# A change to a kernel

A Trainium2 kernel in Tile for eight cores. Each change is traced through the code before it is run; then its result is given, and at the end why.

## The inputs

From the reference program:

~~~python
D_MODEL = 1024
BATCH = 1
SEQ = 512
DEPTH = 1
D_A = 1024
CONV_A = 3
D_B = 1024
CONV_B = 31
D_C = 1024
N_HEADS_C = 8
HEAD_C = D_C // N_HEADS_C
CHUNK = 128
N_BRANCH = 3
SPLITS = (D_A, 2 * D_A, 3 * D_A, 3 * D_A + D_B, 3 * D_A + 2 * D_B, 3 * D_A + 2 * D_B + 2 * D_C)
D_IN = 3 * D_A + 2 * D_B + 2 * D_C + N_BRANCH * D_MODEL
N_GROUPS_MOE = 4
EXPERTS_PER_GROUP = 8
N_EXPERTS = N_GROUPS_MOE * EXPERTS_PER_GROUP
TOP_K = 2
D_FF_EXPERT = 512
MOE_BLOCK = 128
RMS_EPS = 1e-6
LN_EPS = 1e-5
kernel_name = "hybrid_conv_gmlp_hmoe_encoder"
_drawn_inputs = setup_float32
def setup_float32(seed: int = 0) -> dict:
    key = jax.random.key(0)
    ks = jax.random.split(key, 26)
    def nrm(k, shape, scale):
        return jax.random.normal(k, shape, jnp.float32) * scale
    def gain(k, shape):
        return 1.0 + 0.02 * jax.random.normal(k, shape, jnp.float32)
    L, D = DEPTH, D_MODEL
    return {
        "x": nrm(ks[0], (BATCH, SEQ, D), 1.0),
        "norm_mix": gain(ks[1], (L, D)),
        "w_in": nrm(ks[2], (L, D, D_IN), D ** -0.5),
        "conv_a": nrm(ks[3], (L, CONV_A, D_A), CONV_A ** -0.5),
        "w_a_out": nrm(ks[4], (L, D_A, D), D_A ** -0.5),
        "conv_b": nrm(ks[5], (L, CONV_B, D_B), CONV_B ** -0.5),
        "ln_b_g": gain(ks[6], (L, D_B)),
        "ln_b_b": nrm(ks[7], (L, D_B), 0.02),
        "w_b_out": nrm(ks[8], (L, D_B, D), D_B ** -0.5),
        "ln_c_g": gain(ks[9], (L, D_C)),
        "ln_c_b": nrm(ks[10], (L, D_C), 0.02),
        "w_s": nrm(ks[11], (L, N_HEADS_C, CHUNK, CHUNK), CHUNK ** -0.5),
        "b_s": gain(ks[12], (L, N_HEADS_C, CHUNK)),
        "w_c_out": nrm(ks[13], (L, D_C, D), D_C ** -0.5),
        "w_o": nrm(ks[14], (L, D, D), D ** -0.5),
        "norm_ffn": gain(ks[15], (L, D)),
        "w_group": nrm(ks[16], (L, D, N_GROUPS_MOE), D ** -0.5),
        "b_group": nrm(ks[17], (L, N_GROUPS_MOE), 0.01),
        "w_router": nrm(ks[18], (L, D, N_EXPERTS), D ** -0.5),
        "b_router": nrm(ks[19], (L, N_EXPERTS), 0.01),
        "w1": nrm(ks[20], (L, N_EXPERTS, D, D_FF_EXPERT), D ** -0.5),
        "w3": nrm(ks[21], (L, N_EXPERTS, D, D_FF_EXPERT), D ** -0.5),
        "w2": nrm(ks[22], (L, N_EXPERTS, D_FF_EXPERT, D), D_FF_EXPERT ** -0.5),
        "norm_final": gain(ks[23], (D,)),
    }
def setup_float32(seed=0):
    import zlib
    import numpy as np
    out = dict(_drawn_inputs(seed))
    spreads = {}
    factors = {'ln_b_g': 14.351,
     'ln_b_b': 16.005,
     'ln_c_g': 17.052,
     'ln_c_b': 17.515,
     'b_s': 16.673,
     'b_group': 23.65,
     'b_router': 19.996,
     'norm_final': 8.436,
     'norm_ffn': 4.401}
    for name, (base, spread) in spreads.items():
        noise = np.random.default_rng([zlib.crc32(name.encode()), seed]).standard_normal(out[name].shape)
        drawn = base * np.exp(spread * noise) if base else spread * noise
        out[name] = __import__('jax').numpy.asarray(drawn.astype(out[name].dtype))
    for name, factor in factors.items():
        out[name] = (out[name] * factor).astype(out[name].dtype)
    return out
def setup_inputs():
    return {k: jnp.asarray(v).astype(jnp.bfloat16) for k, v in setup_float32(0).items()}
~~~

## The kernel

This version passes the check below.

~~~python
import concourse.bass as bass
import concourse.tile as tile
from concourse import mybir
DT = mybir.dt
F32, F32R, BF16, F16, U32 = DT.float32, DT.float32r, DT.bfloat16, DT.float16, DT.uint32
AF = mybir.ActivationFunctionType
ALU = mybir.AluOpType
AX = mybir.AxisListType
PSUM = bass.MemoryType.PSUM
GROUPS = [list(range(8))]
D = 1024
T = 512
FF = 512
NCH = 4
CORES = ("core_a", "core_b", "hbm")
def input_shard_spec():
    return {
        "conv_a": (None, None, CORES),
        "conv_b": (None, None, CORES),
        "w_a_out": (None, None, CORES),
        "w_b_out": (None, None, CORES),
        "w_c_out": (None, None, CORES),
        "w_o": (None, None, CORES),
        "ln_b_g": (None, CORES),
        "ln_b_b": (None, CORES),
        "ln_c_g": (None, CORES),
        "ln_c_b": (None, CORES),
        "w_s": (None, CORES, None, None),
        "b_s": (None, CORES, None),
        "w_group": (None, CORES, None),
        "w_router": (None, CORES, None),
    }
def kernel(tc, ins, outs):
    nc = tc.nc
    out = outs[0]
    pools = []
    def pool(**kw):
        p = tc.tile_pool(**kw)
        pools.append(p)
        return p.__enter__()
    const = pool(name="const", bufs=1)
    scr = pool(name="scr", bufs=1)
    ps = pool(name="ps", bufs=8, space=PSUM)
    dram = pool(name="dram", bufs=1, space=bass.MemoryType.DRAM)
    KB = 1024
    OFS = dict(xt=0, hs=8, ZC=0, ZA=8, ZB=16, hT=24, diag=40, LG=0, Y=0, OF=8, X2s=16, MT=24, X2=32,
               xe0=88, xe1=90, ye0=92, ye1=94)
    for i, n in enumerate(("v", "u", "val", "gate", "xa", "ca", "ba", "ga", "gc", "gb")):
        OFS["w_" + n] = 56 + 4 * i
    for g in (2, 3):
        for i, n in enumerate(("w1", "w3", "w2")):
            OFS[f"{n}_{g}"] = 40 + 24 * (g - 2) + 8 * i
    WOF = dict(v=0, val=2, sg=4, u=6, zc=2, zt=8, vn=10, gt=0, xa=4, t0=10, zn=2, sh=4, th=0, t_ga=12, t_gc=14,
               t_gb=16, macc=6, tmp=8, x2T=10, S=12, zp=18, tp=20.25, yc_in=22.5, ya_in=23.5, yb_in=24.5, m16=25.5,
               x2b=26.5, of=27.5, sa0=0, sa1=2, ac0=4, ac1=5, iota=28.5)
    wk = pool(name="wk", bufs=1)
    def wt(shape, dtype, name):
        return wk.tile(shape, dtype, name=name, offset=int(WOF[name] * KB))
    ov = pool(name="ov", bufs=1)
    def big(shape, dtype, name):
        return ov.tile(shape, dtype, name=name, offset=OFS[name] * KB)
    def bank(shape, dtype=F32):
        return ps.tile(shape, dtype, tag="bank", name="bank")
    pid = nc.sync.partition_id()
    pid_v = nc.vector.partition_id()
    ctx = nc.allow_non_contiguous_dma(reason="small per-channel vectors")
    ctx.__enter__()
    xt = big([128, NCH, D], BF16, "xt")
    xin = ins["x"][0].rearrange("(c p) d -> p c d", p=128)
    for c in range(NCH):
        nc.sync.dma_start(out=xt[:, c, :], in_=xin[:, c, :])
    def colvec(name, src, n=1):
        t = const.tile([128, n], BF16, name=name + "_b")
        nc.sync.dma_start(out=t[:], in_=src)
        f = const.tile([128, n], F32, name=name)
        nc.vector.tensor_copy(out=f[:], in_=t[:])
        return f
    gmix = colvec("gmix", ins["norm_mix"][0].rearrange("(k p) -> p k", p=128), 8)
    BL = dict(xa=0, ba=1, ca=2, val=3, gate=4, u=5, v=6, ga=7, gb=8, gc=9)
    ORDER = ["v", "u", "val", "gate", "xa", "ca", "ba", "ga", "gc", "gb"]
    w_in = ins["w_in"][0].rearrange("(k p) n -> p k n", p=128)
    wraw = {}
    wst = pool(name="wst", bufs=2)
    wr = {}
    for nme in ORDER:
        w = wst.tile([128, 8, 128], BF16, name="wraw", tag="wraw")
        nc.sync.dma_start(out=w[:], in_=w_in[:, :, bass.ds(pid * 128 + BL[nme] * 1024, 128)])
        r = big([128, 8, 128], F32R, "w_" + nme)
        nc.gpsimd.tensor_copy(out=r[:], in_=w[:])
        wr[nme] = r
        if nme == "gate":
            cb = colvec("cb", ins["conv_b"][0].rearrange("k c -> c k"), 31)
            ca_w = colvec("ca_w", ins["conv_a"][0].rearrange("k c -> c k"), 3)
            wsb = const.tile([128, 128], BF16, name="wsb")
            nc.sync.dma_start(out=wsb[:], in_=ins["w_s"][0, 0])
            lcg = colvec("lcg", ins["ln_c_g"].rearrange("o c -> c o"))
            lcb_row = const.tile([1, 128], BF16, name="lcb_row")
            nc.sync.dma_start(out=lcb_row[:], in_=ins["ln_c_b"][:, :])
            bs_row = const.tile([1, 128], BF16, name="bs_row")
            nc.sync.dma_start(out=bs_row[:], in_=ins["b_s"][0])
            lbg = colvec("lbg", ins["ln_b_g"].rearrange("o c -> c o"))
            lbb = colvec("lbb", ins["ln_b_b"].rearrange("o c -> c o"))
    xs = const.tile([128, NCH, 128], BF16, name="xs")
    nc.sync.dma_start(out=xs[:], in_=xin[:, :, bass.ds(pid * 128, 128)])
    wo = {}
    for nme in ("w_a_out", "w_c_out", "w_b_out", "w_o"):
        t = const.tile([128, 8, 128], BF16, name=nme)
        nc.sync.dma_start(out=t[:], in_=ins[nme][0].rearrange("(k p) n -> p k n", p=128))
        wo[nme] = t
    gffn = colvec("gffn", ins["norm_ffn"][0].rearrange("(k p) -> p k", p=128), 8)
    gffn_s = colvec("gffn_s", ins["norm_ffn"][0, bass.ds(pid * 128, 128)].rearrange("(p o) -> p o", o=1))
    wgr_b = const.tile([128, 36], BF16, name="wgr_b")
    nc.sync.dma_start(out=wgr_b[:, 0:4], in_=ins["w_group"][0])
    nc.sync.dma_start(out=wgr_b[:, 4:36], in_=ins["w_router"][0])
    bias_b = const.tile([128, 36], BF16, name="bias_b")
    nc.sync.dma_start(out=bias_b[:, 0:4], in_=ins["b_group"].to_broadcast((128, 4)) if False else ins["b_group"][0].partition_broadcast(128))
    nc.sync.dma_start(out=bias_b[:, 4:36], in_=ins["b_router"][0].partition_broadcast(128))
    gfin_b = const.tile([128, 512], BF16, name="gfin_b")
    for h in range(2):
        nc.sync.dma_start(out=gfin_b[h * 64:(h + 1) * 64, :],
                          in_=ins["norm_final"][h * 512:(h + 1) * 512].partition_broadcast(64))
    w1 = ins["w1"][0].rearrange("e (k p) f -> e p k f", p=128)
    w3 = ins["w3"][0].rearrange("e (k p) f -> e p k f", p=128)
    w2 = ins["w2"][0].rearrange("e (k p) f -> e p k f", p=128)
    W1, W3, W2 = [], [], []
    ew = pool(name="ew", bufs=1)
    def load_expert(g, after=None):
        et = (lambda s, n: ew.tile(s, BF16, name=n)) if g < 2 else (lambda s, n: big(s, BF16, n))
        a = et([128, 8, FF], f"w1_{g}")
        b = et([128, 8, FF], f"w3_{g}")
        c = et([128, 4, D], f"w2_{g}")
        if after is not None:
            for t in (a, b, c):
                nc.vector.tensor_copy(out=t[:, 0, 0:1], in_=after)
        nc.sync.dma_start(out=a[:], in_=w1[bass.ds(pid + 8 * g, 1)].rearrange("o p k f -> (o p) k f"))
        nc.sync.dma_start(out=b[:], in_=w3[bass.ds(pid + 8 * g, 1)].rearrange("o p k f -> (o p) k f"))
        nc.sync.dma_start(out=c[:], in_=w2[bass.ds(pid + 8 * g, 1)].rearrange("o p k f -> (o p) k f"))
        W1.append(a)
        W3.append(b)
        W2.append(c)
    identf = const.tile([128, 128], F32, name="identf")
    nc.gpsimd.memset(identf[:], 1.0)
    nc.gpsimd.affine_select(out=identf[:], in_=identf[:], pattern=[[-1, 128]], compare_op=ALU.is_equal,
                            fill=0.0, base=0, channel_multiplier=1)
    ident2 = const.tile([128, 128], BF16, name="ident2")
    nc.vector.tensor_scalar_mul(out=ident2[:], in0=identf[:], scalar1=2.0)
    identb = const.tile([128, 128], BF16, name="identb")
    nc.vector.tensor_copy(out=identb[:], in_=identf[:])
    onesb = const.tile([128, 128], BF16, name="onesb")
    nc.gpsimd.memset(onesb[:], 1.0)
    upper = const.tile([128, 128], BF16, name="upper")
    nc.gpsimd.affine_select(out=upper[:], in_=onesb[:], pattern=[[1, 128]], compare_op=ALU.is_gt,
                            fill=0.0, base=0, channel_multiplier=-1)
    iota = wt([128, 512], F16, "iota")
    nc.gpsimd.iota(out=iota[:], pattern=[[1, 512]], base=0, channel_multiplier=0,
                   allow_small_or_imprecise_dtypes=True)
    meta = const.tile([128, NCH, 3], F16, name="meta")
    nc.gpsimd.iota(out=meta[:, :, 0], pattern=[[128, NCH]], base=0, channel_multiplier=1,
                   allow_small_or_imprecise_dtypes=True)
    nc.gpsimd.memset(meta[:, :, 2], 1.0)
    ybuf = dram.tile([T, D], BF16, name="ybuf")
    zero = scr.tile([128, D], BF16, name="zero")
    nc.gpsimd.memset(zero[:], 0.0)
    nhalf = const.tile([128, NCH], F32, name="nhalf")
    nc.gpsimd.memset(nhalf[:], -0.5)
    def inv_sqrt(dst, src):
        nc.gpsimd.tensor_tensor(out=dst, in0=src, in1=nhalf[:, 0:src.shape[1]], op=ALU.pow)
    ss = const.tile([128, NCH], F32, name="ss")
    rs = const.tile([128, NCH], F32, name="rs")
    hs = big([128, NCH, D], F32, "hs")
    for c in range(NCH):
        junk = scr.tile([128, D], BF16, name="junk", tag="junk")
        nc.scalar.activation(out=junk[:], in_=xt[:, c, :], func=AF.Square, accum_out=ss[:, c:c + 1])
        nc.vector.tensor_scalar(out=rs[:, c:c + 1], in0=ss[:, c:c + 1], scalar1=1.0 / D, scalar2=1e-6,
                                op0=ALU.mult, op1=ALU.add)
        inv_sqrt(rs[:, c:c + 1], rs[:, c:c + 1])
        nc.vector.tensor_scalar_mul(out=hs[:, c, :], in0=xt[:, c, :], scalar1=rs[:, c:c + 1])
    hT = big([128, 8, T], F32R, "hT")
    for k in range(8):
        p = bank([128, T])
        for c in range(NCH):
            nc.tensor.transpose(p[:, c * 128:(c + 1) * 128], hs[:, c, k * 128:(k + 1) * 128], identf[:])
        if k % 2 == 0:
            nc.vector.tensor_scalar_mul(out=hT[:, k, :], in0=p[:], scalar1=gmix[:, k:k + 1])
        else:
            nc.scalar.activation(out=hT[:, k, :], in_=p[:], func=AF.Copy, scale=gmix[:, k:k + 1])
    diag = big([128, 31, 128], F32R, "diag")
    for k in range(31):
        nc.vector.tensor_scalar(out=diag[:, k, :], in0=identf[:], scalar1=cb[:, k:k + 1], scalar2=0.5,
                                op0=ALU.mult, op1=ALU.mult)
    wsT = const.tile([128, 128], F32R, name="wsT")
    p = bank([128, 128], BF16)
    nc.tensor.transpose(p[:], wsb[:], identb[:])
    nc.vector.tensor_copy(out=wsT[:], in_=p[:])
    wsTb = const.tile([128, 128], BF16, name="wsTb")
    nc.vector.tensor_copy(out=wsTb[:], in_=p[:])
    lcb_all = const.tile([128, 128], BF16, name="lcb_all")
    p = bank([128, 128])
    nc.tensor.matmul(p[:], lhsT=onesb[0:1, :], rhs=lcb_row[:], start=True, stop=True)
    nc.vector.tensor_copy(out=lcb_all[:], in_=p[:])
    rct = const.tile([128, 128], F32, name="rct")
    p = bank([128, 128])
    nc.tensor.matmul(p[:], lhsT=lcb_all[:], rhs=wsTb[:], start=True, stop=False)
    nc.tensor.matmul(p[:], lhsT=onesb[0:1, :], rhs=bs_row[:], start=False, stop=True)
    nc.vector.tensor_copy(out=rct[:], in_=p[:])
    hbg = const.tile([128, 1], F32, name="hbg")
    nc.vector.tensor_scalar_mul(out=hbg[:], in0=lbg[:], scalar1=0.5)
    hbb = const.tile([128, 1], F32, name="hbb")
    nc.vector.tensor_scalar_mul(out=hbb[:], in0=lbb[:], scalar1=0.5)
    gw = const.tile([128, 36], F32, name="gw")
    nc.vector.tensor_scalar_mul(out=gw[:], in0=wgr_b[:], scalar1=gffn_s[:])
    biasf = const.tile([128, 36], F32, name="biasf")
    nc.vector.tensor_copy(out=biasf[:], in_=bias_b[:])
    for c in range(NCH):
        nc.sync.dma_start(out=ybuf[c * 128:(c + 1) * 128, :], in_=zero[:])
    def proj(nme):
        p = bank([128, T])
        for k in range(8):
            nc.tensor.matmul(p[:], lhsT=wr[nme][:, k, :], rhs=hT[:, k, :], start=k == 0, stop=k == 7)
        return p
    def allgather(dst, src, pat):
        with tc.collective(replica_groups=GROUPS, shared_outs=[dst], sems=1) as cc:
            (recv,) = cc.sems
            inc = cc.remote_dma_broadcast_einops(dst, src, remote_sem=recv, repeat=pat)
            cc.wait_inc(recv, inc, acquire=[dst])
    def ln_stats(src3, nme):
        st = const.tile([128, 2 * NCH], F32, name=nme + "_st")
        sq = scr.tile([128, NCH, 128], F32, name="sq", tag="sq")
        nc.vector.tensor_reduce(out=st[:, 0:NCH], in_=src3, axis=AX.X, op=ALU.add)
        nc.scalar.activation(out=sq[:], in_=src3, func=AF.Square)
        nc.vector.tensor_reduce(out=st[:, NCH:], in_=sq[:], axis=AX.X, op=ALU.add)
        sa = const.tile([128, 8, 2 * NCH], F32, name=nme + "_sa")
        allgather(sa[:], st[:], "R p f -> S p R f")
        sm = const.tile([128, 2 * NCH], F32, name=nme + "_sm")
        nc.vector.tensor_reduce(out=sm[:], in_=sa[:].rearrange("p r f -> p f r"), axis=AX.X, op=ALU.add)
        mv = const.tile([128, 2 * NCH], F32, name=nme + "_mv")
        nc.vector.tensor_scalar_mul(out=mv[:], in0=sm[:], scalar1=1.0 / D)
        m2 = const.tile([128, NCH], F32, name=nme + "_m2")
        nc.vector.tensor_mul(out=m2[:], in0=mv[:, 0:NCH], in1=mv[:, 0:NCH])
        rstd = const.tile([128, NCH], F32, name=nme + "_rstd")
        nc.vector.tensor_sub(out=rstd[:], in0=mv[:, NCH:], in1=m2[:])
        nc.vector.tensor_scalar(out=rstd[:], in0=rstd[:], scalar1=0.0, scalar2=1e-5, op0=ALU.max, op1=ALU.add)
        inv_sqrt(rstd[:], rstd[:])
        return mv, rstd
    pv = bank([128, NCH, 128])
    for c in range(NCH):
        for k in range(8):
            nc.tensor.matmul(pv[:, c, :], lhsT=hT[:, k, c * 128:(c + 1) * 128], rhs=wr["v"][:, k, :],
                             start=k == 0, stop=k == 7)
    v = wt([128, NCH, 128], F32, "v")
    nc.scalar.activation(out=v[:], in_=pv[:], func=AF.Gelu_apprx_tanh)
    vm, vr = ln_stats(v[:], "lc")
    p = proj("val")
    val = wt([128, T], F32, "val")
    nc.vector.tensor_copy(out=val[:], in_=p[:])
    p = proj("gate")
    sg = wt([128, T], F32, "sg")
    nc.scalar.activation(out=sg[:], in_=p[:], func=AF.Tanh, scale=0.5)
    zp = wt([128, T + 32], F32R, "zp")
    nc.gpsimd.memset(zp[:, 0:16].bitcast(F32), 0.0)
    nc.gpsimd.memset(zp[:, 16 + T:].bitcast(F32), 0.0)
    nc.vector.scalar_tensor_tensor(out=zp[:, 16:16 + T], in0=sg[:], scalar=1.0, in1=val[:], op0=ALU.add, op1=ALU.mult)
    p = proj("u")
    u = wt([128, T], F32, "u")
    nc.scalar.activation(out=u[:], in_=p[:], func=AF.Gelu_apprx_tanh)
    pz = bank([128, T])
    for k in range(31):
        nc.tensor.matmul(pz[:], lhsT=diag[:, k, :], rhs=zp[:, 1 + k:1 + k + T], start=k == 0, stop=k == 30)
    zc = wt([128, T], F32, "zc")
    nc.scalar.activation(out=zc[:], in_=pz[:], func=AF.Copy)
    pzt = bank([128, NCH, 128])
    for c in range(NCH):
        nc.tensor.transpose(pzt[:, c, :], zc[:, c * 128:(c + 1) * 128], identf[:])
    zt = wt([128, NCH, 128], F32, "zt")
    nc.vector.tensor_copy(out=zt[:], in_=pzt[:])
    zm, zr = ln_stats(zt[:], "lb")
    vn = wt([128, NCH, 128], F32R, "vn")
    for c in range(NCH):
        nc.vector.tensor_scalar(out=vn[:, c, :], in0=v[:, c, :], scalar1=vm[:, c:c + 1], scalar2=vr[:, c:c + 1],
                                op0=ALU.subtract, op1=ALU.mult)
    pc = bank([128, NCH, 128])
    for c in range(NCH):
        nc.tensor.matmul(pc[:, c, :], lhsT=vn[:, c, :], rhs=wsT[:], start=True, stop=True)
    gt = wt([128, NCH, 128], F32, "gt")
    nc.vector.scalar_tensor_tensor(out=gt[:], in0=pc[:], scalar=lcg[:], in1=rct[:].unsqueeze(1).to_broadcast((128, NCH, 128)),
                                   op0=ALU.mult, op1=ALU.add)
    yc_in = wt([128, T], F16, "yc_in")
    nc.vector.tensor_mul(out=yc_in[:], in0=gt[:].rearrange("p c f -> p (c f)"), in1=u[:])
    ZC = big([128, 8, T], F16, "ZC")
    allgather(ZC[:], yc_in[:], "R p f -> S p R f")
    load_expert(0, yc_in[:, 0:1])
    load_expert(1, yc_in[:, 0:1])
    p = proj("xa")
    xa = wt([128, T], F32, "xa")
    nc.scalar.activation(out=xa[:], in_=p[:], func=AF.Copy)
    p = proj("ca")
    tp = wt([128, T + 2], F32, "tp")
    nc.gpsimd.memset(tp[:, 0:1], 0.0)
    nc.gpsimd.memset(tp[:, T + 1:], 0.0)
    nc.vector.tensor_mul(out=tp[:, 1:1 + T], in0=p[:], in1=xa[:])
    t0 = wt([128, T], F32, "t0")
    nc.vector.tensor_scalar_mul(out=t0[:], in0=tp[:, 0:T], scalar1=ca_w[:, 0:1])
    for k in (1, 2):
        nc.vector.scalar_tensor_tensor(out=t0[:], in0=tp[:, k:k + T], scalar=ca_w[:, k:k + 1], in1=t0[:],
                                       op0=ALU.mult, op1=ALU.add)
    p = proj("ba")
    ya_in = wt([128, T], F16, "ya_in")
    nc.vector.tensor_mul(out=ya_in[:], in0=p[:], in1=t0[:])
    ZA = big([128, 8, T], F16, "ZA")
    allgather(ZA[:], ya_in[:], "R p f -> S p R f")
    zn = wt([128, NCH, 128], F32, "zn")
    for c in range(NCH):
        nc.vector.tensor_scalar(out=zn[:, c, :], in0=zt[:, c, :], scalar1=zm[:, c:c + 1], scalar2=zr[:, c:c + 1],
                                op0=ALU.subtract, op1=ALU.mult)
    pzn = bank([128, T])
    for c in range(NCH):
        nc.tensor.transpose(pzn[:, c * 128:(c + 1) * 128], zn[:, c, :], identf[:])
    sh = wt([128, T], F32, "sh")
    th = wt([128, T], F32, "th")
    nc.scalar.activation(out=sh[:], in_=pzn[:], func=AF.Identity, scale=hbg[:], bias=hbb[:])
    nc.scalar.activation(out=th[:], in_=pzn[:], func=AF.Tanh, scale=hbg[:], bias=hbb[:])
    yb_in = wt([128, T], F16, "yb_in")
    nc.vector.scalar_tensor_tensor(out=yb_in[:], in0=th[:], scalar=1.0, in1=sh[:], op0=ALU.add, op1=ALU.mult)
    ZB = big([128, 8, T], F16, "ZB")
    allgather(ZB[:], yb_in[:], "R p f -> S p R f")
    G = {}
    for nme in ("ga", "gc", "gb"):
        p = proj(nme)
        t = wt([128, T], F32, "t_" + nme)
        nc.scalar.activation(out=t[:], in_=p[:], func=AF.Tanh, scale=0.5)
        G[nme] = t
    macc = wt([128, T], F32, "macc")
    tmp = wt([128, T], F32, "tmp")
    m16 = wt([128, T], F16, "m16")
    for i, (Z, wn, gn) in enumerate(((ZC, "w_c_out", "gc"), (ZA, "w_a_out", "ga"), (ZB, "w_b_out", "gb"))):
        p = bank([128, T])
        for r in range(8):
            nc.tensor.matmul(p[:], lhsT=wo[wn][:, r, :], rhs=Z[:, r, :], start=r == 0, stop=r == 7)
        dst = macc if i == 0 else tmp
        nc.vector.scalar_tensor_tensor(out=dst[:], in0=G[gn][:], scalar=1.0, in1=p[:], op0=ALU.add, op1=ALU.mult)
        if i:
            nc.vector.tensor_add(out=(macc if i == 1 else m16)[:], in0=macc[:], in1=tmp[:])
    MT = big([128, 8, T], F16, "MT")
    allgather(MT[:], m16[:], "R p f -> S p R f")
    px = bank([128, T])
    for c in range(NCH):
        nc.tensor.matmul(px[:, c * 128:(c + 1) * 128], lhsT=xs[:, c, :], rhs=ident2[:], start=c == 0, stop=False,
                         skip_group_check=True)
    for r in range(8):
        nc.tensor.matmul(px[:], lhsT=wo["w_o"][:, r, :], rhs=MT[:, r, :], start=False, stop=r == 7,
                         skip_group_check=True)
    x2T = wt([128, T], F32, "x2T")
    nc.scalar.activation(out=x2T[:], in_=px[:], func=AF.Copy, scale=0.5)
    pl = bank([128, NCH, 36])
    for c in range(NCH):
        nc.tensor.matmul(pl[:, c, :], lhsT=x2T[:, c * 128:(c + 1) * 128], rhs=gw[:], start=True, stop=True)
    pt = bank([128, NCH, 128])
    for c in range(NCH):
        nc.tensor.transpose(pt[:, c, :], x2T[:, c * 128:(c + 1) * 128], identf[:])
    lg = const.tile([128, NCH, 37], F32, name="lg")
    nc.vector.tensor_copy(out=lg[:, :, 0:36], in_=pl[:])
    x2b = wt([128, NCH, 128], BF16, "x2b")
    nc.scalar.activation(out=x2b[:], in_=pt[:], func=AF.Copy)
    x2q = scr.tile([128, NCH, 128], F32, name="sq", tag="sq")
    nc.scalar.activation(out=x2q[:], in_=pt[:], func=AF.Square)
    nc.vector.tensor_reduce(out=lg[:, :, 36], in_=x2q[:], axis=AX.X, op=ALU.add)
    LG = big([128, 8, NCH, 37], F32, "LG")
    X2 = big([128, 8, NCH, 128], BF16, "X2")
    with tc.collective(replica_groups=GROUPS, shared_outs=[LG[:], X2[:]], sems=2) as cc:
        r0, r1 = cc.sems
        inc = cc.remote_dma_broadcast_einops(LG[:], lg[:], remote_sem=r0, repeat="R p c f -> S p R c f")
        inc1 = cc.remote_dma_broadcast_einops(X2[:], x2b[:], remote_sem=r1, repeat="R p c f -> S p R c f")
        cc.wait_inc(r0, inc, acquire=[LG[:]])
        cc.wait_inc(r1, inc1, acquire=[X2[:]])
    load_expert(2, X2[:, 7, 0, 0:1])
    load_expert(3, X2[:, 7, 0, 0:1])
    L = const.tile([128, NCH, 37], F32, name="L")
    nc.vector.tensor_reduce(out=L[:], in_=LG[:].rearrange("p r c f -> p c f r"), axis=AX.X, op=ALU.add)
    rt = const.tile([128, NCH], F32, name="rt")
    nc.vector.tensor_scalar(out=rt[:], in0=L[:, :, 36], scalar1=1.0 / D, scalar2=1e-6, op0=ALU.mult, op1=ALU.add)
    inv_sqrt(rt[:], rt[:])
    lo = const.tile([128, NCH, 36], F32, name="lo")
    nc.vector.tensor_mul(out=lo[:], in0=L[:, :, 0:36], in1=rt[:].unsqueeze(2).to_broadcast((128, NCH, 36)))
    nc.vector.tensor_add(out=lo[:], in0=lo[:], in1=biasf[:].unsqueeze(1).to_broadcast((128, NCH, 36)))
    gm = const.tile([128, NCH], F32, name="gm")
    nc.vector.reduce_max(out=gm[:], in_=lo[:, :, 0:4], axis=AX.X)
    gd = const.tile([128, NCH, 4], F32, name="gd")
    nc.vector.tensor_sub(out=gd[:], in0=lo[:, :, 0:4], in1=gm[:].unsqueeze(2).to_broadcast((128, NCH, 4)))
    oh = const.tile([128, NCH, 4], F32, name="oh")
    nc.vector.tensor_scalar(out=oh[:], in0=gd[:], scalar1=0.0, scalar2=None, op0=ALU.is_equal)
    ge = const.tile([128, NCH, 4], F32, name="ge")
    nc.scalar.activation(out=ge[:], in_=gd[:], func=AF.Exp)
    gsum = const.tile([128, NCH], F32, name="gsum")
    nc.vector.tensor_reduce(out=gsum[:], in_=ge[:], axis=AX.X, op=ALU.add)
    e4 = const.tile([128, NCH, 4, 8], F32, name="e4")
    nc.vector.tensor_mul(out=e4[:], in0=lo[:, :, 4:36].rearrange("p c (g e) -> p c g e", g=4),
                         in1=oh[:].unsqueeze(3).to_broadcast((128, NCH, 4, 8)))
    el = const.tile([128, NCH, 8], F32, name="el")
    nc.vector.tensor_reduce(out=el[:], in_=e4[:].rearrange("p c g e -> p c e g"), axis=AX.X, op=ALU.add)
    m1 = const.tile([128, NCH], F32, name="m1")
    nc.vector.reduce_max(out=m1[:], in_=el[:], axis=AX.X)
    is1 = const.tile([128, NCH, 8], F32, name="is1")
    nc.vector.tensor_tensor(out=is1[:], in0=el[:], in1=m1[:].unsqueeze(2).to_broadcast((128, NCH, 8)), op=ALU.is_equal)
    el2 = const.tile([128, NCH, 8], F32, name="el2")
    nc.vector.scalar_tensor_tensor(out=el2[:], in0=is1[:], scalar=-1e30, in1=el[:], op0=ALU.mult, op1=ALU.add)
    m2 = const.tile([128, NCH], F32, name="m2")
    nc.vector.reduce_max(out=m2[:], in_=el2[:], axis=AX.X)
    is2 = const.tile([128, NCH, 8], F32, name="is2")
    nc.vector.tensor_tensor(out=is2[:], in0=el2[:], in1=m2[:].unsqueeze(2).to_broadcast((128, NCH, 8)), op=ALU.is_equal)
    dd = const.tile([128, NCH], F32, name="dd")
    nc.vector.tensor_sub(out=dd[:], in0=m2[:], in1=m1[:])
    ed = const.tile([128, NCH], F32, name="ed")
    nc.scalar.activation(out=ed[:], in_=dd[:], func=AF.Exp)
    den = const.tile([128, NCH], F32, name="den")
    nc.vector.scalar_tensor_tensor(out=den[:], in0=ed[:], scalar=1.0, in1=gsum[:], op0=ALU.add, op1=ALU.mult)
    wt1 = const.tile([128, NCH], F32, name="wt1")
    nc.vector.reciprocal(out=wt1[:], in_=den[:])
    wt2 = const.tile([128, NCH], F32, name="wt2")
    nc.vector.tensor_mul(out=wt2[:], in0=wt1[:], in1=ed[:])
    me1 = is1[:, :, bass.ds(pid_v, 1)].rearrange("p c o -> p (c o)")
    me2 = is2[:, :, bass.ds(pid_v, 1)].rearrange("p c o -> p (c o)")
    sel = const.tile([128, NCH], F32, name="sel")
    nc.vector.tensor_add(out=sel[:], in0=me1, in1=me2)
    selg = const.tile([128, NCH, 4], BF16, name="selg")
    nc.vector.tensor_mul(out=selg[:], in0=oh[:], in1=sel[:].unsqueeze(2).to_broadcast((128, NCH, 4)))
    pp = bank([128, NCH, 4])
    for c in range(NCH):
        nc.tensor.matmul(pp[:, c, :], lhsT=upper[:], rhs=selg[:, c, :], start=True, stop=c == 0)
        for b in range(c):
            nc.tensor.matmul(pp[:, c, :], lhsT=onesb[:], rhs=selg[:, b, :], start=False, stop=b == c - 1)
    wa = const.tile([128, NCH], F32, name="wa")
    nc.vector.tensor_mul(out=wa[:], in0=me1, in1=wt1[:])
    wb = const.tile([128, NCH], F32, name="wb")
    nc.vector.tensor_mul(out=wb[:], in0=me2, in1=wt2[:])
    nc.vector.tensor_add(out=meta[:, :, 1], in0=wa[:], in1=wb[:])
    gofs = const.tile([128, 4], F32, name="gofs")
    nc.gpsimd.iota(out=gofs[:], pattern=[[128, 4]], base=1, channel_multiplier=0,
                   allow_small_or_imprecise_dtypes=True)
    sl4 = const.tile([128, NCH, 4], F32, name="sl4")
    nc.vector.tensor_add(out=sl4[:], in0=pp[:], in1=gofs[:].unsqueeze(1).to_broadcast((128, NCH, 4)))
    nc.vector.tensor_mul(out=sl4[:], in0=sl4[:], in1=selg[:])
    slot = const.tile([128, NCH], F32, name="slot")
    nc.vector.tensor_reduce(out=slot[:], in_=sl4[:], axis=AX.X, op=ALU.add)
    nc.vector.tensor_scalar_add(out=slot[:], in0=slot[:], scalar1=-1.0)
    X2s = big([128, 8, NCH, 128], BF16, "X2s")
    for c in range(NCH):
        nc.scalar.activation(out=X2s[:, :, c, :], in_=X2[:, :, c, :], func=AF.Copy, scale=rt[:, c:c + 1])
    S = wt([128, NCH, 512], BF16, "S")
    for c in range(NCH):
        nc.vector.tensor_scalar(out=S[:, c, :], in0=iota[:], scalar1=slot[:, c:c + 1], scalar2=None, op0=ALU.is_equal)
    pm = bank([128, 4, 4])
    for g in range(4):
        for c in range(NCH):
            nc.tensor.matmul(pm[:, g, 0:3], lhsT=S[:, c, g * 128:(g + 1) * 128], rhs=meta[:, c, :],
                             start=c == 0, stop=c == NCH - 1)
    ms = const.tile([128, 4, 3], F32, name="ms")
    nc.vector.tensor_copy(out=ms[:], in_=pm[:, :, 0:3])
    ixf = const.tile([128, 4], F32, name="ixf")
    nc.vector.tensor_scalar(out=ixf[:], in0=ms[:, :, 2], scalar1=-4096.0, scalar2=4096.0, op0=ALU.mult, op1=ALU.add)
    nc.vector.tensor_add(out=ixf[:], in0=ixf[:], in1=ms[:, :, 0])
    idx = const.tile([128, 4], U32, name="idx")
    nc.vector.tensor_copy(out=idx[:], in_=ixf[:])
    gB = gffn[:].unsqueeze(2)
    for g in range(4):
        xe = big([128, 8, 128], BF16, f"xe{g % 2}")
        for h in range(2):
            p = bank([128, 4, 128])
            for i in range(4):
                k = h * 4 + i
                for c in range(NCH):
                    nc.tensor.matmul(p[:, i, :], lhsT=X2s[:, k, c, :], rhs=S[:, c, g * 128:(g + 1) * 128],
                                     start=c == 0, stop=c == NCH - 1)
            nc.vector.tensor_mul(out=xe[:, h * 4:(h + 1) * 4, :], in0=p[:],
                                 in1=gB[:, h * 4:(h + 1) * 4, :].to_broadcast((128, 4, 128)))
        pa = bank([128, 4, 128])
        pb = bank([128, 4, 128])
        for W, pq in ((W1[g], pa), (W3[g], pb)):
            for f in range(4):
                for k in range(8):
                    nc.tensor.matmul(pq[:, f, :], lhsT=W[:, k, f * 128:(f + 1) * 128], rhs=xe[:, k, :],
                                     start=k == 0, stop=k == 7)
        sa = wt([128, 4, 128], F32, f"sa{g % 2}")
        nc.scalar.activation(out=sa[:], in_=pa[:], func=AF.Silu)
        ac = wt([128, 4, 128], BF16, f"ac{g % 2}")
        nc.vector.tensor_mul(out=ac[:], in0=sa[:], in1=pb[:])
        ye = big([128, D], BF16, f"ye{g % 2}")
        for h in range(2):
            p = bank([128, 512])
            for f in range(4):
                nc.tensor.matmul(p[:], lhsT=ac[:, f, :], rhs=W2[g][:, f, h * 512:(h + 1) * 512],
                                 start=f == 0, stop=f == 3)
            if h == 0:
                nc.vector.tensor_scalar_mul(out=ye[:, 0:512], in0=p[:], scalar1=ms[:, g, 1:2])
            else:
                nc.scalar.activation(out=ye[:, 512:], in_=p[:], func=AF.Copy, scale=ms[:, g, 1:2])
        nc.gpsimd.indirect_dma_start(out=ybuf[:, :], out_offset=bass.IndirectOffsetOnAxis(ap=idx[:, g:g + 1], axis=0),
                                     in_=ye[:], in_offset=None, bounds_check=T - 1, oob_is_err=False)
    tokf = const.tile([128, NCH], F32, name="tokf")
    nc.gpsimd.iota(out=tokf[:], pattern=[[128, NCH]], base=0, channel_multiplier=1,
                   allow_small_or_imprecise_dtypes=True)
    own = const.tile([128, NCH, 64], BF16, name="own")
    for c in range(NCH):
        nc.vector.tensor_scalar(out=own[:, c, :], in0=iota[:, bass.ds(pid_v * 64, 64)], scalar1=tokf[:, c:c + 1],
                                scalar2=None, op0=ALU.is_equal)
    Y = big([128, 8, 512], BF16, "Y")
    with tc.collective(replica_groups=GROUPS, shared_outs=[Y[:]], sems=1) as cc:
        (recv,) = cc.sems
        inc = cc.remote_dma_broadcast_einops(Y[:], ybuf[:, :], remote_sem=recv,
                                             rearrange="R (S t) (h d) -> S (h t) R d", sizes={"h": 2})
        cc.wait_inc(recv, inc, acquire=[Y[:]])
    po = bank([128, 512])
    for h in range(2):
        for c in range(NCH):
            nc.tensor.matmul(po[h * 64:(h + 1) * 64, :], lhsT=own[:, c, :], rhs=X2[:, h * 4:(h + 1) * 4, c, :],
                             start=c == 0, stop=False, skip_group_check=True)
    for r in range(8):
        nc.tensor.matmul(po[:], lhsT=identb[:], rhs=Y[:, r, :], start=False, stop=r == 7, skip_group_check=True)
    fsq = scr.tile([128, 512], BF16, name="fsq", tag="junk")
    fss = const.tile([128, 1], F32, name="fss")
    nc.scalar.activation(out=fsq[:], in_=po[:], func=AF.Square, accum_out=fss[:])
    pair = const.tile([128, 128], F32, name="pair")
    nc.vector.tensor_copy(out=pair[:], in_=identf[:])
    nc.vector.tensor_add(out=pair[:, 0:64], in0=pair[:, 0:64], in1=identf[:, 64:128])
    nc.vector.tensor_add(out=pair[:, 64:128], in0=pair[:, 64:128], in1=identf[:, 0:64])
    pf = bank([128, 2])
    nc.tensor.matmul(pf[:, 0:1], lhsT=pair[:], rhs=fss[:], start=True, stop=True)
    fr = const.tile([128, 1], F32, name="fr")
    nc.vector.tensor_scalar(out=fr[:], in0=pf[:, 0:1], scalar1=1.0 / D, scalar2=1e-6, op0=ALU.mult, op1=ALU.add)
    inv_sqrt(fr[:], fr[:])
    of = wt([128, 512], BF16, "of")
    nc.vector.scalar_tensor_tensor(out=of[:], in0=po[:], scalar=fr[:], in1=gfin_b[:], op0=ALU.mult, op1=ALU.mult)
    OF = big([128, 8, 512], BF16, "OF")
    allgather(OF[:], of[:], "R p f -> S p R f")
    oap = out[0].rearrange("(r t) d -> t r d", r=8)
    for h in range(2):
        nc.sync.dma_start(out=oap[:, :, h * 512:(h + 1) * 512], in_=OF[h * 64:(h + 1) * 64, :, :])
    ctx.__exit__(None, None, None)
    for p in reversed(pools):
        p.__exit__(None, None, None)
~~~

## The check

Each version is built for the chip and then run in the instruction-level simulator with its race detector on. The run must end, and the outputs must be finite and agree with the reference within bounds. A version can fail by a data race, a semaphore race, a deadlock, NaN or inf, wrong values, a read of memory that it has not written, or a refusal by the build. The simulator fills memory that was never written with NaN and refuses most reads of bytes that still belong to an earlier tile. Tile gives a tile its slot at its first write; tiles of one tag take their slots in the order in which the code first writes them, while other ready work may be reordered; a deadlock over slots is found when the kernel is built.

## Change 1, to the kernel above

~~~diff
--- before.py
+++ after.py
@@ -2,7 +2,7 @@
 import concourse.tile as tile
 from concourse import mybir
 DT = mybir.dt
-F32, F32R, BF16, F16, U32 = DT.float32, DT.float32r, DT.bfloat16, DT.float16, DT.uint32
+F32, F32R, BF16, F16, U32, I32 = DT.float32, DT.float32r, DT.bfloat16, DT.float16, DT.uint32, DT.int32
 AF = mybir.ActivationFunctionType
 ALU = mybir.AluOpType
 AX = mybir.AxisListType
@@ -424,77 +424,131 @@
     selg = const.tile([128, NCH, 4], BF16, name="selg")
     nc.vector.tensor_mul(out=selg[:], in0=oh[:], in1=sel[:].unsqueeze(2).to_broadcast((128, NCH, 4)))
     pp = bank([128, NCH, 4])
+    pc = bank([128, 4])
+    for c in range(NCH):
+        nc.tensor.matmul(pc[:], lhsT=onesb[:], rhs=selg[:, c, :], start=c == 0, stop=c == NCH - 1)
     for c in range(NCH):
         nc.tensor.matmul(pp[:, c, :], lhsT=upper[:], rhs=selg[:, c, :], start=True, stop=c == 0)
         for b in range(c):
             nc.tensor.matmul(pp[:, c, :], lhsT=onesb[:], rhs=selg[:, b, :], start=False, stop=b == c - 1)
+    cnt = const.tile([128, 5], I32, name="cnt")
+    nc.vector.tensor_scalar(out=cnt[:, 0:4], in0=pc[:], scalar1=1.0, scalar2=128.0, op0=ALU.max, op1=ALU.min)
     wa = const.tile([128, NCH], F32, name="wa")
     nc.vector.tensor_mul(out=wa[:], in0=me1, in1=wt1[:])
     wb = const.tile([128, NCH], F32, name="wb")
     nc.vector.tensor_mul(out=wb[:], in0=me2, in1=wt2[:])
     nc.vector.tensor_add(out=meta[:, :, 1], in0=wa[:], in1=wb[:])
+    X2s = big([128, 8, NCH, 128], BF16, "X2s")
+    for c in range(NCH):
+        nc.scalar.activation(out=X2s[:, :, c, :], in_=X2[:, :, c, :], func=AF.Copy, scale=rt[:, c:c + 1])
+    pos = const.tile([128, NCH, 4], F32, name="pos")
+    nc.vector.tensor_copy(out=pos[:], in_=pp[:])
     gofs = const.tile([128, 4], F32, name="gofs")
     nc.gpsimd.iota(out=gofs[:], pattern=[[128, 4]], base=1, channel_multiplier=0,
                    allow_small_or_imprecise_dtypes=True)
-    sl4 = const.tile([128, NCH, 4], F32, name="sl4")
-    nc.vector.tensor_add(out=sl4[:], in0=pp[:], in1=gofs[:].unsqueeze(1).to_broadcast((128, NCH, 4)))
-    nc.vector.tensor_mul(out=sl4[:], in0=sl4[:], in1=selg[:])
-    slot = const.tile([128, NCH], F32, name="slot")
-    nc.vector.tensor_reduce(out=slot[:], in_=sl4[:], axis=AX.X, op=ALU.add)
-    nc.vector.tensor_scalar_add(out=slot[:], in0=slot[:], scalar1=-1.0)
-    X2s = big([128, 8, NCH, 128], BF16, "X2s")
-    for c in range(NCH):
-        nc.scalar.activation(out=X2s[:, :, c, :], in_=X2[:, :, c, :], func=AF.Copy, scale=rt[:, c:c + 1])
-    S = wt([128, NCH, 512], BF16, "S")
-    for c in range(NCH):
-        nc.vector.tensor_scalar(out=S[:, c, :], in0=iota[:], scalar1=slot[:, c:c + 1], scalar2=None, op0=ALU.is_equal)
-    pm = bank([128, 4, 4])
-    for g in range(4):
+    nc.vector.tensor_reduce(out=cnt[:, 4:5], in_=pc[:], axis=AX.X, op=ALU.max)
+    counts = const.tile([128, 4], F32, name="counts")
+    nc.vector.tensor_copy(out=counts[:], in_=pc[:])
+    gB = gffn[:].unsqueeze(2)
+    def moe_round(rnd):
+        sl4 = const.tile([128, NCH, 4], F32, name="sl4")
+        selm = const.tile([128, NCH, 4], F32, name="selm")
+        nc.vector.scalar_tensor_tensor(out=selm[:], in0=pos[:], scalar=128.0 * (rnd + 1), in1=selg[:],
+                                       op0=ALU.is_lt, op1=ALU.mult)
+        nc.vector.tensor_add(out=sl4[:], in0=pos[:], in1=gofs[:].unsqueeze(1).to_broadcast((128, NCH, 4)))
+        if rnd:
+            nc.vector.scalar_tensor_tensor(out=selm[:], in0=pos[:], scalar=128.0 * rnd, in1=selm[:],
+                                           op0=ALU.is_ge, op1=ALU.mult)
+            nc.vector.tensor_scalar_add(out=sl4[:], in0=sl4[:], scalar1=-128.0 * rnd)
+            c2 = const.tile([128, 4], F32, name="c2")
+            nc.vector.tensor_scalar(out=c2[:], in0=counts[:], scalar1=-128.0 * rnd, scalar2=1.0, op0=ALU.add,
+                                    op1=ALU.max)
+            nc.vector.tensor_scalar_min(out=cnt[:, 0:4], in0=c2[:], scalar1=128.0)
+        nc.vector.tensor_mul(out=sl4[:], in0=sl4[:], in1=selm[:])
+        slot = const.tile([128, NCH], F32, name="slot")
+        nc.vector.tensor_reduce(out=slot[:], in_=sl4[:], axis=AX.X, op=ALU.add)
+        nc.vector.tensor_scalar_add(out=slot[:], in0=slot[:], scalar1=-1.0)
+        _, ns = nc.values_load_multi_w_load_instructions(
+            cnt[0:1, 0:4], engines=[mybir.EngineType.PE], min_val=1, max_val=128,
+            skip_runtime_bounds_check_because="clamped to 1..128")
+        shp = [nc.tensor.shape_register(g) for g in range(4)]
+        for g in range(4):
+            nc.tensor.move_shape([shp[g]], [[(1, ns[g])]])
+        S = wt([128, NCH, 512], BF16, "S")
         for c in range(NCH):
-            nc.tensor.matmul(pm[:, g, 0:3], lhsT=S[:, c, g * 128:(g + 1) * 128], rhs=meta[:, c, :],
-                             start=c == 0, stop=c == NCH - 1)
-    ms = const.tile([128, 4, 3], F32, name="ms")
-    nc.vector.tensor_copy(out=ms[:], in_=pm[:, :, 0:3])
-    ixf = const.tile([128, 4], F32, name="ixf")
-    nc.vector.tensor_scalar(out=ixf[:], in0=ms[:, :, 2], scalar1=-4096.0, scalar2=4096.0, op0=ALU.mult, op1=ALU.add)
-    nc.vector.tensor_add(out=ixf[:], in0=ixf[:], in1=ms[:, :, 0])
-    idx = const.tile([128, 4], U32, name="idx")
-    nc.vector.tensor_copy(out=idx[:], in_=ixf[:])
-    gB = gffn[:].unsqueeze(2)
-    for g in range(4):
-        xe = big([128, 8, 128], BF16, f"xe{g % 2}")
-        for h in range(2):
-            p = bank([128, 4, 128])
-            for i in range(4):
-                k = h * 4 + i
-                for c in range(NCH):
-                    nc.tensor.matmul(p[:, i, :], lhsT=X2s[:, k, c, :], rhs=S[:, c, g * 128:(g + 1) * 128],
-                                     start=c == 0, stop=c == NCH - 1)
-            nc.vector.tensor_mul(out=xe[:, h * 4:(h + 1) * 4, :], in0=p[:],
-                                 in1=gB[:, h * 4:(h + 1) * 4, :].to_broadcast((128, 4, 128)))
-        pa = bank([128, 4, 128])
-        pb = bank([128, 4, 128])
-        for W, pq in ((W1[g], pa), (W3[g], pb)):
-            for f in range(4):
-                for k in range(8):
-                    nc.tensor.matmul(pq[:, f, :], lhsT=W[:, k, f * 128:(f + 1) * 128], rhs=xe[:, k, :],
-                                     start=k == 0, stop=k == 7)
-        sa = wt([128, 4, 128], F32, f"sa{g % 2}")
-        nc.scalar.activation(out=sa[:], in_=pa[:], func=AF.Silu)
-        ac = wt([128, 4, 128], BF16, f"ac{g % 2}")
-        nc.vector.tensor_mul(out=ac[:], in0=sa[:], in1=pb[:])
-        ye = big([128, D], BF16, f"ye{g % 2}")
-        for h in range(2):
-            p = bank([128, 512])
-            for f in range(4):
-                nc.tensor.matmul(p[:], lhsT=ac[:, f, :], rhs=W2[g][:, f, h * 512:(h + 1) * 512],
-                                 start=f == 0, stop=f == 3)
-            if h == 0:
-                nc.vector.tensor_scalar_mul(out=ye[:, 0:512], in0=p[:], scalar1=ms[:, g, 1:2])
-            else:
-                nc.scalar.activation(out=ye[:, 512:], in_=p[:], func=AF.Copy, scale=ms[:, g, 1:2])
-        nc.gpsimd.indirect_dma_start(out=ybuf[:, :], out_offset=bass.IndirectOffsetOnAxis(ap=idx[:, g:g + 1], axis=0),
-                                     in_=ye[:], in_offset=None, bounds_check=T - 1, oob_is_err=False)
+            nc.vector.tensor_scalar(out=S[:, c, :], in0=iota[:], scalar1=slot[:, c:c + 1], scalar2=None,
+                                    op0=ALU.is_equal)
+        ms = const.tile([128, 4, 3], F32, name="ms")
+        idx = const.tile([128, 4], U32, name="idx")
+        xes, acs = {}, {}
+        def matmul_n(g, o, lhsT, rhs, start, stop):
+            if not start:
+                o, rhs = o.shape_from_register(shp[g]), rhs.shape_from_register(shp[g])
+            nc.tensor.matmul(o, lhsT=lhsT, rhs=rhs, start=start, stop=stop)
+        def gather(g):
+            xe = big([128, 8, 128], BF16, f"xe{g % 2}")
+            for h in range(2):
+                p = bank([128, 4, 128])
+                for i in range(4):
+                    k = h * 4 + i
+                    for c in range(NCH):
+                        matmul_n(g, p[:, i, :], X2s[:, k, c, :], S[:, c, g * 128:(g + 1) * 128], c == 0, c == NCH - 1)
+                nc.vector.tensor_mul(out=xe[:, h * 4:(h + 1) * 4, :], in0=p[:],
+                                     in1=gB[:, h * 4:(h + 1) * 4, :].to_broadcast((128, 4, 128)))
+            xes[g] = xe
+        def up(g):
+            pa = bank([128, 4, 128])
+            pb = bank([128, 4, 128])
+            for W, pq in ((W1[g], pa), (W3[g], pb)):
+                for f in range(4):
+                    for k in range(8):
+                        matmul_n(g, pq[:, f, :], W[:, k, f * 128:(f + 1) * 128], xes[g][:, k, :], k == 0, k == 7)
+            sa = wt([128, 4, 128], F32, f"sa{g % 2}")
+            nc.scalar.activation(out=sa[:], in_=pa[:], func=AF.Silu)
+            ac = wt([128, 4, 128], BF16, f"ac{g % 2}")
+            nc.vector.tensor_mul(out=ac[:], in0=sa[:], in1=pb[:])
+            acs[g] = ac
+        def down(g):
+            ye = big([128, D], BF16, f"ye{g % 2}")
+            for h in range(2):
+                p = bank([128, 512])
+                for f in range(4):
+                    nc.tensor.matmul(p[:], lhsT=acs[g][:, f, :], rhs=W2[g][:, f, h * 512:(h + 1) * 512],
+                                     start=f == 0, stop=f == 3)
+                if h == 0:
+                    nc.vector.tensor_scalar_mul(out=ye[:, 0:512], in0=p[:], scalar1=ms[:, g, 1:2])
+                else:
+                    nc.scalar.activation(out=ye[:, 512:], in_=p[:], func=AF.Copy, scale=ms[:, g, 1:2])
+            nc.gpsimd.indirect_dma_start(out=ybuf[:, :],
+                                         out_offset=bass.IndirectOffsetOnAxis(ap=idx[:, g:g + 1], axis=0),
+                                         in_=ye[:], in_offset=None, bounds_check=T - 1, oob_is_err=False)
+        gather(0)
+        pm = bank([128, 4, 4])
+        for g in range(4):
+            for c in range(NCH):
+                nc.tensor.matmul(pm[:, g, 0:3], lhsT=S[:, c, g * 128:(g + 1) * 128], rhs=meta[:, c, :],
+                                 start=c == 0, stop=c == NCH - 1)
+        nc.vector.tensor_copy(out=ms[:], in_=pm[:, :, 0:3])
+        ixf = const.tile([128, 4], F32, name="ixf")
+        nc.vector.tensor_scalar(out=ixf[:], in0=ms[:, :, 2], scalar1=-4096.0, scalar2=4096.0, op0=ALU.mult,
+                                op1=ALU.add)
+        nc.vector.tensor_add(out=ixf[:], in0=ixf[:], in1=ms[:, :, 0])
+        nc.vector.tensor_copy(out=idx[:], in_=ixf[:])
+        gather(1)
+        up(0)
+        for g in range(1, 4):
+            if g < 3:
+                gather(g + 1)
+            up(g)
+            down(g - 1)
+        down(3)
+    moe_round(0)
+    top = nc.values_load(cnt[0:1, 4:5], min_val=0, max_val=T, skip_runtime_bounds_check_because="a count of tokens")
+    with tc.If(top > 128):
+        moe_round(1)
+        with tc.If(top > 256):
+            moe_round(2)
+            moe_round(3)
     tokf = const.tile([128, NCH], F32, name="tokf")
     nc.gpsimd.iota(out=tokf[:], pattern=[[128, NCH]], base=0, channel_multiplier=1,
                    allow_small_or_imprecise_dtypes=True)
~~~

### Trace

1. Hunks in order.
 - The dtype line adds I32.
 - A new bank `pc` [128,4] takes four matmuls. `cnt` [128,5] I32 gets clamped counts in columns 0:4.
 - `X2s` moves up. `pos` copies `pp`. `cnt[:, 4:5]` gets a max reduce, and `counts` copies `pc`.
 - The expert code becomes `moe_round(rnd)` with new tiles `selm` and `c2`, PE count registers `ns` and shape registers `shp`.
 - Expert stages `gather`, `up` and `down` are staggered over tags xe0/xe1, sa0/sa1, ac0/ac1, ye0/ye1 and `bank`.
 - Round 0 is unconditional. Rounds 1 to 3 sit under `tc.If(top > 128)` and a nested `If`.

2. New operands. `pc` sums `selg` over 128 partitions (`onesb` as lhsT) and four chunks, so every partition holds the same four counts. `tensor_scalar` reads PSUM and writes SBUF as int32: one PSUM input on VectorE, legal by the Trainium skill's PSUM page. The counts are whole numbers at most 512, exact in fp32 and int32. The max reduce into int32 accumulates no sum, so nothing loses precision in it. `pos`, `selm`, `counts` and `c2` are SBUF tiles. GpSimd receives no PSUM operand.

3. Names and first writers. `pc` earlier named the gate product's bank, and that value's last use is the `gt` line. `cnt[:, 0:4]` is written before the PE load in round 0, and `cnt[:, 4:5]` before `values_load`. `pos` is filled before `selm`. `X2s` is still written before `gather(0)`. `idx` and `ms` are written after `gather(1)`'s predecessors and before `down(0)`, their first reader. Each has its writer first.

4. Slot arithmetic, round 0. A token at chunk c with `pos` = 0 in group 2 gets 0 + (1+256) = 257, times `selm` = 1, less 1: slot 256. With `pos` = 127 the slot is 383, the last of that group. An unselected token gives 0 − 1 = −1 and matches no `iota`. With `pos` = 128, `is_lt` 128 is false, so it waits for round 1, where 128+257−128−1 = 256. The bounds partition tokens as [0,128), [128,256), [256,384), [384,512). All 512 tokens are covered by four rounds, and the thresholds 128 and 256 open them correctly.

5. Suspicion: do shortened matmuls leave wrong columns? `matmul_n` uses full width for `start`, and `ns[g]` columns afterwards. Take count 32. The gather's first matmul (c = 0) writes all 128 columns; c = 1..3 add to columns 0..31. Columns 32..127 of `S` for that group are zero, because slots are dense from 128g up. Those PSUM columns hold zero, which is also their full sum. `xe` is then zero there, and so are the k = 0 product in `up`, `Silu` and `ac`. For count 0 the clamp gives one column, also all zero. For count 128 the full width runs. The results equal the old ones.

6. PSUM bits. By the Trainium skill's PSUM page `first_mm` clears the bits over the whole bank, and later matmuls accumulate where bits are set. In `p[:, i, :]` the group i = 0 is finished before i = 1 starts, so its cleared bits no longer matter; its data stays. Within i the full-width start sets all 128 columns, so the n-column adds accumulate. The VectorE read of all 128 columns meets only written elements. Could the group check object that the stop covers only n columns? Start and stop alternate properly in one bank and on the same quadrants; the printed lines do not show a check by column. This stays as a residual doubt.

7. Shape registers. `move_shape` gives step 1, count n. The narrowed operands `p[:, i, :]`, `S[:, c, ...]`, `pq[:, f, :]` and `xes[g][:, k, :]` all have one free dimension with step 1 and size 128, so the replacement fits; the clamp 1..128 keeps it inside. Register writes and their users are both on PE.

8. Staggered order. Sequence: gather0, pm, gather1, up0, gather2, up1, down0, gather3, up2, down1, up3, down2, down3. `xe0` for g = 2 is written after up0, its last reader; `xe1` for g = 3 after up1. `ac0` for g = 2 is written in up2, after down0; `ac1` for g = 3 in up3, after down1. `ye0` for g = 2 follows the scatter of g = 0. Every reuse comes after its predecessor's last reader in code order, so no slot cycle arises.

9. Banks. Eight slots; demand per stage is two, plus `pm`, `pp`, `pc`. Each bank's evacuation depends only on earlier work: `pc` ends at `counts`, `pp` at `pos`, `pa` at `Silu`, `pb` at the product. Does `pm`'s evacuation wait on something behind it? It needs `S` and `meta` only. No cycle.

10. Space. Bytes per partition before: `ov` 98304, `wk` 30208, `ew` 49152, `wst` 4096, `scr` 6144, const about 21088: 208992 of about 212,800. The additions `cnt`, `pos`, `selm`, `counts`, `c2` take about 224 with 32-byte padding: 209216. It fits.

11. Conditional rounds. Const and `wk` tiles of repeated names reuse one slot; the round 0 tiles' last accesses precede the `If`. `cnt[:, 0:4]` is rewritten after the PE load of round 0, a tracked WAR. The rewritten region does not touch column 4, which `top` uses. Each core has 4 experts; on average 512·2/32 = 32 tokens reach one. The passing code has only 128 slots per expert, so this input presumably keeps within them and the branch is not taken. Either way the scatter targets distinct rows and `Y` follows the last write of `ybuf`.

12. Weighing. No race, deadlock or value fault has followed from the lines. The riskiest new access is the full-width PSUM read after n-column accumulation; the line `if not start:` closes it, as the first matmul writes every column. What remains is builder acceptance of register shapes, nested `If` and the int32 max. The forecast is a pass.

Verdict before the run: it passes the check (chance of passing: 69 in 100).

### Result

The version passed the check.

## Why change 1 passed

A near version read memory that it had not written, or went out of bounds:

~~~text
concourse.bass_interp.WorkerFailure: Worker process crashed during simulation: 1 (exit code 1), 2 (exit code 1), 3 (exit code 1), 4 (exit code 1), 5 (exit code 1), 6 (exit code 1), 7 (exit code 1), 8 (exit code 1)
Worker 1 raised RuntimeError: Attempt to read data for psum tensor bank_880 (id: 34) accessed memory that's potentially conflicting with
- bank_667 (line 63, id: 26)
(The other workers' errors are in this exception's `raised`, and on stderr.)
~~~

From that version to this one:

~~~diff
--- before.py
+++ after.py
@@ -482,4 +482,8 @@
         idx = const.tile([128, 4], U32, name="idx")
         xes, acs = {}, {}
+        def matmul_n(g, o, lhsT, rhs, start, stop):
+            if not start:
+                o, rhs = o.shape_from_register(shp[g]), rhs.shape_from_register(shp[g])
+            nc.tensor.matmul(o, lhsT=lhsT, rhs=rhs, start=start, stop=stop)
         def gather(g):
             xe = big([128, 8, 128], BF16, f"xe{g % 2}")
@@ -489,7 +493,5 @@
                     k = h * 4 + i
                     for c in range(NCH):
-                        nc.tensor.matmul(p[:, i, :].shape_from_register(shp[g]), lhsT=X2s[:, k, c, :],
-                                         rhs=S[:, c, g * 128:(g + 1) * 128].shape_from_register(shp[g]),
-                                         start=c == 0, stop=c == NCH - 1)
+                        matmul_n(g, p[:, i, :], X2s[:, k, c, :], S[:, c, g * 128:(g + 1) * 128], c == 0, c == NCH - 1)
                 nc.vector.tensor_mul(out=xe[:, h * 4:(h + 1) * 4, :], in0=p[:],
                                      in1=gB[:, h * 4:(h + 1) * 4, :].to_broadcast((128, 4, 128)))
@@ -501,8 +503,5 @@
                 for f in range(4):
                     for k in range(8):
-                        nc.tensor.matmul(pq[:, f, :].shape_from_register(shp[g]),
-                                         lhsT=W[:, k, f * 128:(f + 1) * 128],
-                                         rhs=xes[g][:, k, :].shape_from_register(shp[g]),
-                                         start=k == 0, stop=k == 7)
+                        matmul_n(g, pq[:, f, :], W[:, k, f * 128:(f + 1) * 128], xes[g][:, k, :], k == 0, k == 7)
             sa = wt([128, 4, 128], F32, f"sa{g % 2}")
             nc.scalar.activation(out=sa[:], in_=pa[:], func=AF.Silu)
~~~

The risk lies in matmuls whose width comes from a count register. Later reads then take all 128 columns: VectorE by `in0=p[:]` for `xe`, ScalarE by `in_=pa[:]` for `Silu`, VectorE by `in1=pb[:]` for `ac`. With an expert count below 128, a register-shaped chain leaves the columns past the count unwritten in that bank slot.

`if not start:` in `matmul_n` prevents this. The start matmul (c == 0 or k == 0) keeps its full 128 columns, so `bank` owns every byte that is read later, and only the later matmuls are narrowed. The values also hold: slots are dense from 128g, so the columns of `S` past the count are zero, `xe` is zero there, and the skipped additions would add zero.

The near version also narrowed the start matmul. Its message says that a read of `bank_880` touched memory possibly conflicting with `bank_667`: an earlier tile of the same `bank` tag, whose bytes the narrow chain had not overwritten. The message does not name the reading instruction; it is likely one of the three full-width reads. The deciding rule, that bytes still belonging to an earlier tile may not be read, comes from the stated check and this message.

On a chip. No chip run of this version is shown, and a pass in the simulator leaves that open.

The trace in hindsight. Steps 5 and 6 decided it: both rest on the full-width start matmul.

Step 3 is false at "`down(0)`, their first reader" for `ms`: the `ixf` lines read `ms` before `gather(1)`, and only `idx` is first read in `down(0)`. The conclusion, that each has its writer first, stands, since both are written after `gather(0)` and `pm` and before those readers.

Step 11 guessed ("presumably") that the branch is not taken; no printed line shows the counts. Step 10's prior totals were not shown term by term; the growth is small: `cnt` 20, `pos` 64, `selm` 64, `counts` 16, `c2` 16, which is 180 bytes before padding.

The pass settles the doubts about the column-wise group check, the register shapes, the nested `If` and the int32 max being accepted. Whether rounds 1 to 3 executed is not shown.

To carry over. When a matmul's output width becomes a runtime count, check that every PSUM column that a later full-tile read takes has been written through that same tile, here by a full-width start matmul, and that the skipped columns would have added zero or are not used.
